# A change to a kernel

A Trainium2 kernel in raw Bass. Each change is traced through the code before it is run; then its result is given, and at the end why.

## The inputs

From the reference program:

~~~python
D_MODEL = 1024
BATCH = 1
SEQ = 512
DEPTH = 1
DA_HEADS = 8
DA_DH = 64
DA_QK = DA_HEADS * 2 * DA_DH
DA_V = DA_HEADS * 2 * DA_DH
DA_QBLOCK = 128
ROPE_THETA = 10000.0
GDN_HEADS = 8
GDN_DK = 128
GDN_DV = 128
GDN_QK = GDN_HEADS * GDN_DK
GDN_VW = GDN_HEADS * GDN_DV
GDN_CONV_DIM = 2 * GDN_QK + GDN_VW
CONV_K = 5
GDN_CHUNK = 64
N_EXPERTS = 16
EXPERT_FF = 2048
CAP_FACTOR = 2
NORM_EPS = 1e-6
IN_WIDTH = 2 * DA_QK + DA_V + GDN_CONV_DIM + GDN_VW + 4 * GDN_HEADS + 2 * D_MODEL
CHUNK = 64
BAND_PREV = 8
BAND = (BAND_PREV + 1) * CHUNK
REL_CLIP = 256
N_REL = REL_CLIP + CHUNK
W_A = D_MODEL // 2
HEAD_A = 64
H_A = W_A // HEAD_A
W_B = D_MODEL // 2
HEAD_B = 64
H_B = W_B // HEAD_B
DECAY_LORA = 64
A_LORA = 64
GATE_LORA = 128
D_FF = 4 * D_MODEL
ATT_COLS = 3 * W_A
RWKV_COLS = 3 * W_B + DECAY_LORA + A_LORA + GATE_LORA
GATE_COLS = 2 * D_MODEL
IN_COLS = ATT_COLS + RWKV_COLS + GATE_COLS
RMS_EPS = 1e-6
GN_EPS = HEAD_B * 1e-5
NEG_INF = -1e30
def setup_inputs(seed=0):
    out = dict(first_inputs(seed))
    for name, value in second_inputs(seed + 1).items():
        if name != "x":
            out[name + "_2"] = value
    return out
def setup_inputs(seed=0):
    import zlib
    import numpy as np
    out = dict(_drawn_inputs(seed))
    spreads = {}
    factors = {'gdn_norm_w': 3.597,
     'lambda_q1': 3.628,
     'lambda_k1': 8.0,
     'subln_w': 2.994,
     'norm2_w': 2.814,
     'lambda_k2': 2.856}
    for name, (base, spread) in spreads.items():
        noise = np.random.default_rng([zlib.crc32(name.encode()), seed]).standard_normal(out[name].shape)
        drawn = base * np.exp(spread * noise) if base else spread * noise
        out[name] = __import__('jax').numpy.asarray(drawn.astype(out[name].dtype))
    for name, factor in factors.items():
        out[name] = (out[name] * factor).astype(out[name].dtype)
    return out
~~~

## The kernel

This version passes the check below. Parts that the changes do not touch are left out, as marked.

~~~python
import math
from contextlib import ExitStack
import numpy as np
import concourse.bass as bass
from concourse import mybir
F32 = mybir.dt.float32
F32R = mybir.dt.float32r
ALU = mybir.AluOpType
ACT = mybir.ActivationFunctionType
AX = mybir.AxisListType
P = 128
T = 512
TC = T // P
# ... lines 14 to 19 left out
NE = 16
FF = 2048
CAP = 2 * T // NE
# ... lines 23 to 42 left out
for _name, _w in (("ident", P), ("ones", P), ("upto", P), ("from", P), ("cos", T), ("sin", T),
                  ("lev_f", P), ("lev_b", P), ("eye16", HALF), ("par", 2), ("neg_f", P), ("neg_b", P), ("slots", CAP), ("mask4", 4 * P),
# ... lines 45 to 48 left out
def shape_constants():
# ... lines 50 to 54 left out
    put("ident", np.eye(P))
# ... lines 56 to 72 left out
    put("slots", np.arange(1, CAP + 1)[None, :])
# ... lines 74 to 94 left out
CHAINS = (
# ... lines 96 to 106 left out
    "w_low 48, w2_low 65",
    "gct_out 32, ot_out 32, x2_kept 16, eg2_out 48, eg2_back 32",
    "ot_back 16, mo_once0 16, x2_back 32",
# ... lines 110 to 116 stand in the diff
    "at_scores 32, iv_step0 62, mo_used 192, iv_step3 31",
    "at_turned 32, iv_wide0 8, mo_turned 8",
    "at_pv 32, iv_mm0 24, mo_scattered 64, iv_mm3 12",
# ... lines 120 to 135 left out
    "mg_proj 32, m2_proj 26",
    "out_proj 16, o2_proj 16",
    "n1_sq 4, wab_high 1, n2_sq 4, n3_sq 4, n4_sq 4",
# ... lines 139 to 145 stand in the diff
    "ab_ln 2, iv_zero0 4, b_exp 32, iv_diag2 6",
    "ab_decays 3, iv_pt0 8, b_pt 16, iv_lt2 1",
    "at_exp 64, iv_c32_1 16, mo_tanh 32, eg2_done 6, pn1_ln 5",
# ... lines 149 to 184 left out
    "ab_gc 1, gd_rows0 32, t_kk 4",
    "ab_kd 2, gd_erows0 32, t_kp 8",
    "ab_done 2, t_ends 12",
# ... lines 188 to 196 stand in the diff
    "gc_tap 96, mo_start 4",
    "gc_silu 24, mo_pair 15",
    "gn_ss 16, mo_sel 56",
# ... lines 200 to 248 left out
def build_program(nc, a):
    ctx = ExitStack()
    with ctx:
        sbuf_at = (nc.sbuf_base + 127) // 128 * 128
        S = nc.alloc_sbuf_tensor_at("S", [P, M_LOW], F32, offset=sbuf_at)
        LOW = nc.alloc_sbuf_tensor_at("LOW", [P, M_END - M_LOW], F32, offset=sbuf_at + 4 * M_LOW)
        PS = ctx.enter_context(nc.psum_tensor("PS", [P, 8, 512], F32))
        sems = {}
        def sem(name):
            first = CHAIN_OF.get(name, (name, 0))[0]
            if first not in sems:
                sems[first] = ctx.enter_context(nc.semaphore(first))
            return sems[first]
        def count(name, value):
            return sem(name), value + CHAIN_OF.get(name, (name, 0))[1]
        def at(off, *shape):
            n = 1
            for s in shape:
                n *= s
            v = S[:, off:off + n] if off < M_LOW else LOW[:, off - M_LOW:off - M_LOW + n]
            if len(shape) == 2:
                v = v.rearrange("p (a b) -> p a b", a=shape[0])
            elif len(shape) == 3:
                v = v.rearrange("p (a b c) -> p a b c", a=shape[0], b=shape[1])
            return v
        def const(name):
            o, w = CONST[name]
            return S[:, M_CONST + o:M_CONST + o + w]
# ... lines 277 to 291 left out
        def spread(col, n):
            return col.unsqueeze(2).to_broadcast([P, col.shape[1], n])
        def every(m, k):
            return m.unsqueeze(1).to_broadcast([P, k, m.shape[1]])
        def grid(v, k):
            return v.rearrange("p (a b) -> p a b", a=k)
        ident, ones = const("ident"), const("ones")
# ... lines 299 to 305 left out
        rs = small(TC)
# ... lines 307 to 341 left out
        def load(name, src, done, value):
            where[name] = len(loads)
            loads.append((src, done, value))
# ... lines 345 to 364 left out
        def await_slot(eng, name):
            n = where[name]
            eng.wait_ge(*count(f"w_loaded{n % SLOTS}", 16 * (n // SLOTS + 1)))
# ... lines 368 to 370 left out
        def r32(v):
            first = M_LOW if v.tensor.name == LOW.name else 0
            g, o = divmod(first + v.offset - M_HT, SLOT)
# ... lines 374 to 385 left out
        def split_act(act, name):
# ... lines 387 to 390 left out
            if k >= 2:
                _, done, value = loads[where[splits[k - 2]]]
                act.wait_ge(*count(done, value))
# ... lines 394 to 408 left out
        def norm_act(act, tag, ready, weight, first=None):
            act.activation(warm, eps, ACT.Ln).then_inc(sem(tag + "_ln"), 1)
            for tc in range(TC):
                for s, v in ready:
                    if tag == "n4":
                        act.wait_ge(*count(s, v - TC + tc + 1))
                    elif tc == 0:
# ... lines 416 to 421 left out
            act.activation(rs, lnv, ACT.Exp, scale=-0.5).then_inc(sem(tag + "_r"), 1)
# ... lines 423 to 426 left out
        def first_features_act(act):
# ... lines 428 to 438 left out
            act.activation(rs, lnv, ACT.Exp, scale=-0.5).then_inc(sem("n1_r"), 1)
        def first_features_pe(pe):
            pe.wait_ge(*count("ident_in", 16))
            for tc in range(TC):
                pe.wait_ge(*count(f"x_in{tc}", 16))
                for dc in range(DC):
                    mm = pe.transpose(PS[:, dc, block_of(tc)], X[:, tc, dc * P:(dc + 1) * P], ident)
# ... lines 446 to 453 left out
        def rates_dve(dve):
            dve.wait_ge(*count("n1_rates", 1))
            dve.tensor_tensor(const("cos"), PS[:, 4, :], const("cos"), ALU.mult).then_inc(sem("n1_spread"), 1)
            dve.tensor_tensor(const("sin"), PS[:, 4, :], const("sin"), ALU.mult).then_inc(sem("n1_spread"), 1)
# ... lines 458 to 463 left out
        def norm_dve(dve, tag):
            dve.wait_ge(*count(tag + "_r", 1))
            for tc in range(TC):
                dve.tensor_scalar(diag[:, tc, :], ident, rs[:, tc:tc + 1], None, ALU.mult)\
# ... lines 468 to 473 left out
        def paired(tc, dc):
            o = 256 * (dc // 2) + dc % 2
            return X[:, tc, o:256 * (dc // 2 + 1):2]
# ... lines 477 to 483 left out
        def keep_busy(pe, bank, n, width=256):
            for _ in range(n):
                pe.matmul(PS[:, bank, 0:width], ident, const("mask4")[:, 0:width], start=True, stop=True)
        def keep_warm(pe, bank, n):
            for _ in range(n):
                pe.matmul(PS[:, bank, 256:512], ident, const("mask4")[:, 0:256], start=True, stop=True)
# ... lines 490 to 525 left out
        qk_raw = [at(A0 + o, T) for o in (0, 512, 2048, 2560)]
# ... lines 527 to 547 left out
        def attention_pe(pe):
            for p in range(16):
                if p % 2 == 0:
                    await_split(pe, ("qk", p // 2))
                if p >= 4:
                    pe.wait_ge(*count("qk_rot", p - 3))
# ... lines 554 to 558 left out
            for j in range(4):
                half, kh = divmod(j, 2)
                await_split(pe, ("v", j))
                if j == 2:
                    pe.wait_ge(*count("qk_rot", 16))
# ... lines 564 to 569 left out
                for tc in range(TC):
# ... lines 571 to 573 left out
                    if j == 2 and tc == 0:
                        pe.wait_ge(*count("ab_raw", 1))
                        pe.wait_ge(*count("v_done", 4))
                        for c in range(TC):
                            mm = pe.matmul(PS[:, 4, 32 * c:32 * c + 32], ABR[0:64, block_of(c)], const("stack")[0:64, :],
# ... lines 579 to 583 left out
            pe.matmul(PS[:, 4, 0:64], const("upto"), Gd.rearrange("p a b -> p (a b)"), start=True, stop=True)
            pe.matmul(PS[:, 4, 64:128], const("from"), Gd.rearrange("p a b -> p (a b)"), start=True, stop=True)
# ... lines 586 to 599 left out
            def turn(i):
                pe.wait_ge(*count("at_pd", i + 1))
                if i < 2:
                    pe.wait_ge(*count("ab_done", 2))
                    pe.wait_ge(*count("ab_rows", 1))
# ... lines 605 to 609 left out
            def values(i):
                h, qc = i // TC, i % TC
                pe.wait_ge(*count("at_pt", i + 1))
                if qc == 0 and h >= 2:
                    pe.wait_ge(*count("at_o", h - 1))
# ... lines 615 to 618 left out
            for s in range(A_STEPS + 3):
                if s < A_STEPS:
                    scores(s)
                if s == 1:
                    pe.wait_ge(*count("ab_gc", 1))
                    pe.transpose(PS[0:64, 4, 192:320], GC.rearrange("p d c h -> p (d c h)"), ident)\
                        .then_inc(sem("ab_turned"), 1)
# ... lines 626 to 654 left out
        def attention_act(act):
            for p in range(16):
# ... lines 657 to 661 left out
                act.activation(qk_raw[p % 4], PS[:, p % 4, :], ACT.Copy).then_inc(sem("qk_raw"), 1)
# ... lines 663 to 667 left out
                mm.then_inc(sem("qk_rot"), 1)
# ... lines 669 to 701 left out
            def squares(h):
                act.wait_ge(*count("at_o", h + 1))
# ... lines 704 to 708 left out
            for s in range(A_STEPS + 2):
                if s < A_STEPS:
                    exps(s)
                if s == 1:
                    act.wait_ge(*count("ab_turned", 1))
                    act.activation(GCT[0:64, :], PS[0:64, 4, 192:320], ACT.Copy).then_inc(sem("ab_rows"), 1)
# ... lines 715 to 741 left out
        def attention_dve(dve):
            def sine(p):
                dve.wait_ge(*count("qk_rot", p + 1))
# ... lines 745 to 748 left out
            for p in range(16):
                dve.wait_ge(*count("qk_raw", p + 1))
                dve.tensor_tensor(QK[p], qk_raw[p % 4], const("cos"), ALU.mult).then_inc(sem("qk_cos"), 1)
# ... lines 752 to 764 left out
            dve.tensor_tensor(ab, grid(PS[:, 4, 0:128], TC), spread(rs, 32), ALU.mult).then_inc(sem("ab_copied"), 1)
# ... lines 766 to 797 left out
            def mix(i):
# ... lines 799 to 801 left out
                dve.scalar_tensor_tensor(coef[:, i:i + 1], sums[:, i, 0:1], nlam, rcp[:, i, 1:2],
                                         ALU.mult, ALU.mult).then_inc(sem("at_coef"), 1)
                dve.wait_ge(*count("at_coef", i + 1))
# ... lines 805 to 808 left out
            def output(h):
                dve.wait_ge(*count("at_pv", TC * (h + 1)))
                dve.tensor_tensor(OA[:, :, h * P:(h + 1) * P], grid(PS[:, 6 + h % 2, :], TC),
                                  rcp[:, TC * h:TC * h + TC, 0:1].to_broadcast([P, TC, P]), ALU.mult)\
                    .then_inc(sem("at_o"), 1)
# ... lines 814 to 824 left out
            for h in range(AH):
                o = OA[:, :, h * P:(h + 1) * P]
                dve.tensor_tensor(o, o, spread(ors[:, :, h], P), ALU.mult).then_inc(sem("an_scaled"), 1)
# ... lines 828 to 1004 left out
        def inv_odd_corners_dve(dve, w, n):
            for k in range(4):
                q, s = quadrant(k), slice(32 * k + HALF, 32 * k + 2 * HALF)
                dve.tensor_scalar(w["C32"][1][q].rearrange("p (u c) s -> p u c s", u=HG), units(w["PT"])[q, :, :, s],
                                  const("par")[q, 1:2], None, ALU.mult).then_inc(sem(f"iv_c32_{w['l']}"), 1)
        def inv_start_dve(dve, w, n):
            dve.tensor_copy(w["W"], every(const("eye16"), 16)).then_inc(sem(f"iv_step{w['l']}"), 1)
# ... lines 1012 to 1167 left out
        def group_dve(dve, gr):
# ... lines 1169 to 1177 left out
            def scale_keys():
# ... lines 1179 to 1181 left out
                for i in range(HG):
                    t = grid(TOK[:, BACK[i], :], TC)
                    dve.tensor_tensor(t, t, spread(rnorm[:, BACK[i], :], P), ALU.mult).then_inc(sem("gn_scaled"), 1)
# ... lines 1185 to 1218 left out
        def group_pool(pool, gr):
            if gr:
                split_pool(pool, ("g", gr, 1))
            for j in range(8):
# ... lines 1223 to 1234 left out
                if j in (1, 2):
# ... lines 1236 to 1238 left out
                    pool.tensor_tensor(t, t, every(const("neg_b" if d else "neg_f"), 16), ALU.add).then_inc(sem("gd_neg"), 1)
# ... lines 1240 to 1329 left out
        def heads_pool(pool, gr):
# ... lines 1331 to 1333 left out
            for j in range(HG):
                t = grid(TOK[:, j, :], TC)
                pool.tensor_tensor(t, t, spread(rnorm[:, j, :], P), ALU.mult).then_inc(sem("gn_scaled"), 1)
# ... lines 1337 to 1423 left out
                    dve.tensor_tensor(grid(q["R"], HG), grid(PS[:, 4 * d, :], HG), heads_col(NEG_EG, d, c, gr), ALU.mult)\
                        .then_inc(sem(f"sc_t{d}"), 1)
                    dve.wait_ge(*count(f"sc_t{d}", 3 * gr + s))
                    dve.tensor_tensor(grid(q["R"], HG), grid(q["R"], HG), TOK[:, 8:12, block_of(c)], ALU.add)\
# ... lines 1428 to 1443 left out
                        dve.tensor_copy(q["S"], PS[:, 4 * d + 3, :]).then_inc(sem(f"sc_state{d}"), 1)
                        continue
                    dve.tensor_tensor(grid(q["S"], HG), grid(q["S"], HG), beta_col(GL, d, c, gr), ALU.mult)\
                        .then_inc(sem(f"sc_faded{d}"), 1)
                    dve.wait_ge(*count(f"sc_faded{d}", 2 * gr + s))
                    dve.tensor_tensor(q["S"], q["S"], PS[:, 4 * d + 3, :], ALU.add).then_inc(sem(f"sc_state{d}"), 1)
# ... lines 1450 to 1562 left out
        def merge_pe(pe):
# ... lines 1564 to 1584 left out
            def turn(half, tc):
# ... lines 1586 to 1589 left out
                elif n < 6:
# ... lines 1591 to 1593 left out
                for dc in range(4):
                    mm = pe.transpose(PS[:, n % 2, block_of(dc)], paired(tc, 4 * half + dc), ident)
                mm.then_inc(sem("n2_tp"), 1)
            def logits(tc):
                pe.wait_ge(*count("n2_first", tc + 1))
                pe.wait_ge(*count("n2_second", tc + 1))
                for dc in range(DC):
                    mm = pe.matmul(PS[:, 2, tc * NE:(tc + 1) * NE], HT[:, dc, block_of(tc)], w_r[:, dc // 2, dc % 2, :],
# ... lines 1602 to 1604 left out
            for j in range(4):
                half, kh = divmod(j, 2)
# ... lines 1607 to 1625 left out
        def merge_act(act):
# ... lines 1627 to 1655 left out
            act.activation(rs, lnv, ACT.Exp, scale=-0.5).then_inc(sem("n2_r"), 1)
        def merge_dve(dve):
# ... lines 1658 to 1683 left out
            dve.tensor_tensor(weights, weights, spread(vec("norm2", 0, DC), NE), ALU.mult).then_inc(sem("ro_weights"), 1)
# ... lines 1685 to 1755 left out
        M_MOE = M_RING
        MSLOT = DC * 512
        MSLOTS = 6
        moe_ring = [M_MOE + s * MSLOT for s in (5, 2, 0, 1, 4, 3)]
        E0 = M_MOE + MSLOTS * MSLOT
        moe_once = [E0, M_DYN + 25600, M_HT, M_LOW]
# ... lines 1762 to 1767 stand in the diff
        YE = at(E0 + 2048, D)
        SELT = at(E0 + 3072, T)
        SELT2 = at(E0 + 3584, T)
        XE = at(E0 + 4096, DC, P)
        SEL = at(E0 + 5120, TC, P)
        SELR = at(E0 + 5632, TC, P)
# ... lines 1774 to 1777 left out
        R0 = E0 + 8704
        w_r = at(R0, DC // 2, 2, NE)
        LOG = at(R0 + 128, TC, NE)
        AFF = at(R0 + 192, TC, NE)
        rmax = at(R0 + 256, TC)
        rsum = at(R0 + 260, TC)
        rrec = at(R0 + 264, TC)
# ... lines 1785 to 1790 stand in the diff
        CUM = at(E0 + 7168, T)
        MASK = at(E0 + 7680, T)
        ONE = at(E0 + 8192, T)
# ... lines 1794 to 1796 left out
        assert R0 + 480 <= M_DYN + 25600
        PAIRS = NE // 2
        def chunk_kind(k):
            e, k = divmod(k, 12)
# ... lines 1801 to 1804 left out
        def place(i, k):
            if isinstance(i, int) and i == 0:
                if k in ONCE:
                    return moe_once[ONCE[k]], f"mo_once{ONCE[k]}", 16
# ... lines 1809 to 1819 stand in the diff
            _, done, value = place(0 if is_first(i) else 1, k)
            return count(done, value if is_first(i) else i * 64 + value)
        def moe_load(eng, i, k):
            kind, e, q = chunk_kind(k)
            o, done = moe_at(isinstance(i, int), k)
# ... lines 1825 to 1829 left out
                src = src.rearrange("a p x n -> (a p) x n")
            eng.dma_start(dst, src).then_inc(sem(done), 16)
        def moe_loads(eng):
            for k in range(1, 24):
# ... lines 1834 to 1843 stand in the diff
                for k in range(24):
                    eng.wait_ge(*count("mo_used", i * 24 + (k - MSLOTS + 1)))
                    moe_load(eng, bass.ds(i, 1), k)
        def moe_sp(sp):
# ... lines 1848 to 1850 left out
            moe_loads(sp)
        def router_pe(pe):
            pe.wait_ge(*count("ro_aff", 1))
            for tc in range(TC):
# ... lines 1855 to 1860 stand in the diff
            mm.then_inc(sem("ro_turned"), 1)
# ... lines 1862 to 1867 stand in the diff
            dve.tensor_tensor(LOG, grid(PS[:, 2, 0:TC * NE], TC), spread(rs, NE), ALU.mult).then_inc(sem("ro_scaled"), 1)
            dve.wait_ge(*count("ro_scaled", 1))
            dve.tensor_reduce(rmax, LOG, AX.X, ALU.max).then_inc(sem("ro_max"), 1)
            dve.wait_ge(*count("ro_max", 1))
            dve.tensor_tensor(LOG, LOG, spread(rmax, NE), ALU.subtract).then_inc(sem("ro_shift"), 1)
            dve.wait_ge(*count("ro_exp", 1))
# ... lines 1874 to 1877 left out
            dve.tensor_tensor(AFF, AFF, spread(rrec, NE), ALU.mult).then_inc(sem("ro_aff"), 1)
            dve.memset(ONE[0:NE, :], 1.0).then_inc(sem("ro_mask"), 1)
            dve.wait_ge(*count("ro_turned", 1))
            dve.tensor_copy(ATW[0:NE, 0, :], PS[0:NE, 3, :]).then_inc(sem("ro_round"), 1)
            for r in range(CAP // 8):
                dve.wait_ge(*count("ro_round", r + 1))
                dve.max(top8[0:NE, r, :], ATW[0:NE, r % 2, :]).then_inc(sem("ro_top"), 1)
                dve.wait_ge(*count("ro_top", r + 1))
                dve.match_replace(ATW[0:NE, (r + 1) % 2, :], top8[0:NE, r, :], ATW[0:NE, r % 2, :], -1.0)\
                    .then_inc(sem("ro_round"), 1)
            dve.wait_ge(*count("ro_round", CAP // 8 + 1))
# ... lines 1889 to 1899 stand in the diff
            with eng.Fori(1, PAIRS - 1) as i:
                body(i)
            body(PAIRS - 1)
        def is_first(i):
            return isinstance(i, int) and i == 0
        def is_last(i):
            return isinstance(i, int) and i == PAIRS - 1
# ... lines 1907 to 1913 stand in the diff
                    mm = pe.matmul(out, paired(tc, dc), SELR[:, tc, :], start=(tc == 0), stop=(tc == TC - 1))
                return mm
            def gather(i):
                pe.wait_ge(*count("mo_sel", i * 7 + 3))
                for dc in range(DC):
                    mm = gather_block(gathered(dc), dc)
                    if dc % 4 == 3:
                        mm.then_inc(sem("mo_gathered"), 1)
            def gate_up(i, e, m, q):
                k = 12 * e + 4 * m + q
                w = at(moe_at(is_first(i), k)[0], 2, FF)
                pe.wait_ge(*moe_landed(i, k))
                for r in range(2):
                    for g in range(2):
                        for c in range(2):
                            mm = pe.matmul(PS[c * CAP:(c + 1) * CAP, 2 + 2 * m + g, :],
                                           XE[:, 2 * q + r, e * CAP:(e + 1) * CAP],
                                           w[:, r, 1024 * g + 512 * c:1024 * g + 512 * c + 512],
# ... lines 1932 to 1940 stand in the diff
                        pe.wait_ge(*count("mo_x", 2 * q))
                        gate_up(0, 0, 0, q - 1)
            def turn_down(i, e):
                for g in range(2):
# ... lines 1945 to 1947 left out
                    for t in range(4):
                        mm = pe.transpose(PS[:, n % 2, t * P:(t + 1) * P], HTOK2[n % 2][:, t:T:4], ident)
                    mm.then_inc(sem("mo_hturned"), 1)
                pe.wait_ge(*count("mo_y", i * 4))
                for f in range(FF // P):
                    k = 12 * e + 8 + f // 4
                    w = at(moe_at(is_first(i), k)[0], 4, D)
# ... lines 1955 to 1957 left out
                    for half in range(2):
                        c = half if e == 0 else 1 - half
                        mm = pe.matmul(PS[c * CAP:(c + 1) * CAP, 6 + half, :], HE[e][:, f, :],
                                       w[:, f % 4, 512 * half:512 * half + 512],
                                       start=(f == 0), stop=(f == FF // P - 1))
                    if f % 4 == 3:
                        mm.then_inc(sem("mo_used"), 1)
# ... lines 1965 to 1972 left out
            def last_scatter():
# ... lines 1974 to 1984 left out
                for dc in (6, 7):
                    for tc in range(TC):
                        mm = pe.transpose(PS[:, dc, block_of(tc)], X[:, tc, block_of(dc)], ident)
                    mm.then_inc(sem("n3_tp"), 1)
            def first_turns(tc):
                pe.wait_ge(*count("mo_acc", 8 * (PAIRS - 1) + 2 * (tc + 1)))
                for dc in range(6):
                    mm = pe.transpose(PS[:, dc, block_of(tc)], X[:, tc, block_of(dc)], ident)
                    if tc == TC - 1:
                        mm.then_inc(sem("n3_tp"), 1)
            def body(i):
                pe.wait_ge(*count("mo_x", i * 8 + 8))
                gates(i, 0)
                if not is_first(i):
# ... lines 1999 to 2001 left out
                pe.wait_ge(*count("mo_sel", i * 7 + 7))
                for b, sel in enumerate((SELW, SELW2)):
                    for tc in range(TC):
                        mm = pe.transpose(PS[:, b, tc * P:(tc + 1) * P], sel[:, tc, :], ident)
# ... lines 2006 to 2012 left out
            def gates(i, e):
                pe.wait_ge(*count("mo_h", i * 4 + 2 * e))
                for m in range(2):
# ... lines 2016 to 2022 stand in the diff
            pe.wait_ge(*count("mo_he", 4 * PAIRS))
            last_scatter()
        def experts_act(act):
            def take(i):
                for dc in range(DC):
                    act.wait_ge(*count("mo_gathered", dc // 2 + 1 if is_first(i) else i * 2 + 2 + (dc // 4 + 1)))
                    act.activation(XE[:, dc, :], (gathered_first if is_first(i) else gathered)(dc), ACT.Copy,
                                   scale=vec("norm2", dc)).then_inc(sem("mo_x"), 1)
            def body(i):
                for e in range(2):
                    for g in range(2):
                        n = 2 * e + g
                        act.wait_ge(*count("mo_used", i * 24 + (12 * e + 4)))
                        if n or not is_first(i):
                            act.wait_ge(*count("mo_s", i * 4 + n))
                        act.activation(ETH, PS[:, 2 + g, :], ACT.Tanh, scale=0.5).then_inc(sem("mo_tanh"), 1)
                    if e == 1 and not is_last(i):
                        act.wait_ge(*count("mo_used", i * 24 + 20))
# ... lines 2041 to 2047 left out
                    act.wait_ge(*count("mo_used", i * 24 + (12 * e + 12)))
                    if not is_first(i):
                        act.wait_ge(*count("mo_scattered", i * 8))
                    for half in range(2):
                        c = half if e == 0 else 1 - half
                        act.activation(YE[c * CAP:(c + 1) * CAP, 512 * half:512 * half + 512],
                                       PS[c * CAP:(c + 1) * CAP, 6 + half, :], ACT.Copy).then_inc(sem("mo_y"), 1)
# ... lines 2055 to 2060 left out
        def experts_dve(dve):
# ... lines 2062 to 2065 left out
            def select(i, pos, done):
                if is_first(i):
                    pair = POS
                else:
                    dve.tensor_copy(flat2(POS2), pos).then_inc(sem("mo_pair"), 1)
                    dve.wait_ge(*count("mo_pair", done + 1))
                    pair = POS2
                for e in range(2):
                    dve.tensor_tensor(SEL[:, :, e * CAP:(e + 1) * CAP], spread(pair[:, e, :], CAP),
                                      every(const("slots"), TC), ALU.is_equal).then_inc(sem("mo_sel"), 1)
                dve.wait_ge(*count("mo_sel", i * 7 + 2))
# ... lines 2077 to 2082 stand in the diff
                    x = ACCX[:, m // 2, 512 * (m % 2):512 * (m % 2) + 512]
                    dve.tensor_tensor(x, x, PS[:, m % 2, :], ALU.add).then_inc(sem("mo_acc"), 1)
            def body(i):
                dve.tensor_copy(flat2(AFH2), pair_of(AFH, i)).then_inc(sem("mo_pair"), 1)
                dve.wait_ge(*count("mo_pair", i * 2 + 1))
                dve.wait_ge(*count("mo_sel", i * 7 + 3))
                if not is_first(i):
                    dve.wait_ge(*count("mo_turned", i))
                for dst, swap in ((SELW, 0), (SELW2, 1)):
                    for e in range(2):
                        o = (e ^ swap) * CAP
                        dve.tensor_tensor(dst[:, :, o:o + CAP], SEL[:, :, e * CAP:(e + 1) * CAP],
                                          spread(AFH2[:, e, :], CAP), ALU.mult).then_inc(sem("mo_sel"), 1)
                if not is_last(i):
                    select(i + 1, flat2(POS)[:, 2 * TC:][:, bass.ts(i, 2 * TC)], i * 2 + 1)
                for e in range(2):
                    for g in range(2):
                        n = 2 * e + g
                        dve.wait_ge(*count("mo_tanh", i * 4 + (n + 1)))
                        if e or not is_first(i):
# ... lines 2103 to 2106 left out
                    dve.wait_ge(*count("mo_used", i * 24 + (12 * e + 8)))
                    for g in range(2):
                        n = 2 * e + g
                        dve.wait_ge(*count("mo_hturned", i * 4 + max(n - 1, 0)))
# ... lines 2111 to 2124 stand in the diff
            for m in range(8):
                dve.wait_ge(*count("mo_scattered", 8 * (PAIRS - 1) + m + 1))
                s = slice(512 * (m % 2), 512 * (m % 2) + 512)
                dve.tensor_tensor(X[:, m // 2, s], ACCX[:, m // 2, s], PS[:, 6 + m % 2, :], ALU.add).then_inc(sem("mo_acc"), 1)
# ... lines 2129 to 2137 left out
        def final1_act(act):
# ... lines 2139 to 2163 left out
            act.activation(rs, lnv3, ACT.Exp, scale=-0.5).then_inc(sem("n3_r"), 1)
# ... lines 2165 to 2191 left out
        def load2(name, src, dst_shape, done, value):
            where2[name] = len(loads2)
            loads2.append((src, dst_shape, done, value))
# ... lines 2195 to 2219 left out
        for hf in range(2):
            for j in range(8 * hf, 8 * hf + 8):
                load2(("u", j), cols2(a["w_up_2"], 256 * j), full, "up_proj", 2 * (j + 1))
            for j in range(8 * hf, 8 * hf + 8):
                load2(("d", j), a["w_down_2"][0, 256 * j:256 * (j + 1), :].rearrange("(f p) n -> p f n", p=P), rows2,
                      "dn_proj", j + 1)
# ... lines 2226 to 2245 left out
        def split2_act(act, name):
            await2(act, name)
            if not narrow2(name) and turn_full2[name] >= 2:
                _, _, done, value = loads2[where2[full2[turn_full2[name] - 2]]]
                act.wait_ge(*count(done, value))
# ... lines 2251 to 2271 left out
        def await2(eng, name):
            n = where2[name]
            eng.wait_ge(*count(f"w2_loaded{n % SLOTS}", 16 * (n // SLOTS + 1)))
# ... lines 2275 to 2278 left out
        def bias_dve(dve):
# ... lines 2280 to 2282 left out
            dve.tensor_copy(e[:, 0:255], r[:, 0:1].to_broadcast([H2, 255])).then_inc(sem("ext_set"), 1)
            dve.tensor_copy(e[:, 575:TOE], r[:, N_REL - 1:N_REL].to_broadcast([H2, TOE - 575])).then_inc(sem("ext_set"), 1)
# ... lines 2285 to 2309 left out
        def band_pe(pe):
# ... lines 2311 to 2334 left out
            def turn(u):
# ... lines 2336 to 2339 left out
                for d in range(2):
                    for kc in range(tc + 1):
                        mm = pe.transpose(PS[:, 4 + d, block_of(kc)], SB[:, u % 4, d, block_of(kc)], ident)
# ... lines 2343 to 2354 left out
            def early_gates(s):
                j, third = divmod(s - 1, 3)
# ... lines 2357 to 2364 left out
                for r in range(8 * third, 8 * third + 8):
                    dc, one = divmod(r, 3)
# ... lines 2367 to 2383 left out
        def band_act(act):
# ... lines 2385 to 2389 left out
            for tc in range(TC):
                act.wait_ge(*count("b_v", TC + tc + 1))
                act.activation(V2[:, tc, :], PS[:, 4 + tc, :], ACT.Copy, scale=rs[:, tc:tc + 1]).then_inc(sem("b_v_done"), 1)
# ... lines 2393 to 2478 left out
        def turn_pe(pe, n, src):
            if n >= 2:
                pe.wait_ge(*count("t_tok", n - 1 if n < 4 else n))
            for tc in range(TC):
                mm = pe.transpose(PS[:, turned_bank(n), block_of(tc)], src[:, block_of(tc)], ident)
# ... lines 2484 to 2487 left out
        def hat_turn_pe(pe, j):
            m, w = divmod(j, 2)
# ... lines 2490 to 2494 left out
        def bonus_pe(pe, m):
            pe.wait_ge(*count("t_bonus", m + 1))
            for tc in range(TC):
                mm = pe.matmul(PS[:, 5, tc * 8 + 2 * m:tc * 8 + 2 * m + 2], KP[m][:, block_of(tc)], const("pair"),
                               start=True, stop=True)
            mm.then_inc(sem("t_bonus_sum"), 1)
        def shift_pe(pe):
# ... lines 2502 to 2510 left out
            for i in range(1, 14):
# ... lines 2512 to 2524 left out
                if i == 6:
                    pe.wait_ge(*count("r_gates", 8))
                    for m in range(4):
                        pe.wait_ge(*count("t_sq", m + 1))
                        pe.matmul(PS[:, 4 + m, :], const("heads2"), KSQ[m], start=True, stop=True).then_inc(sem("t_sum"), 1)
# ... lines 2530 to 2592 left out
        def shift_dve(dve):
            def decays(m):
# ... lines 2595 to 2602 left out
                dve.tensor_tensor_scan(C, const("reset"), LW[:, m, :], 0.0, ALU.mult, ALU.add).then_inc(sem("t_cum"), 1)
# ... lines 2604 to 2607 left out
                dve.tensor_tensor(Cg, Cg, spread(cmid[:, m, :], P), ALU.subtract).then_inc(sem("t_cs"), 1)
# ... lines 2609 to 2713 left out
        def unit_mask_dve(dve, i):
            m, tc, d = unit(i)
            dve.wait_ge(*count("u_scores", i + 1))
            dve.tensor_tensor(SCO[:, :, 2 * m + d, block_of(tc)], grid(PS[:, unit_bank(i), :], 4),
                              grid(const("mask4"), 4), ALU.mult).then_inc(sem("u_masked"), 1)
# ... lines 2719 to 2896 left out
        def state_dve(dve):
# ... lines 2898 to 2910 left out
            def spreads(c):
# ... lines 2912 to 2916 left out
                dve.scalar_tensor_tensor(y, spread(gm[:, g], 64), -1.0 / 64, y, ALU.mult, ALU.add).then_inc(sem("g_cent"), 1)
# ... lines 2918 to 3051 left out
        def merge2_act(act):
# ... lines 3053 to 3055 left out
            for k in range(4):
                for m in (2, 3):
                    for name in ahead.get((k, m), ()):
                        split2_act(act, name)
                    for j in range(2):
                        g, gate = 8 * (m - 2) + 2 * k + j, MG_T[:, 2 * (m - 2) + j, :]
                        act.wait_ge(*count("m2_scaled", 4 * k + 2 * (m - 2) + j + 1))
                        act.activation(gate, gate, ACT.Tanh, scale=0.5, bias=s_gbh[:, g:g + 1]).then_inc(sem("m2_tanh"), 1)
# ... lines 3064 to 3077 left out
        def merge2_dve(dve):
            for k in range(4):
                for m in range(2):
# ... lines 3081 to 3090 left out
                    for j in range(2):
                        dve.wait_ge(*count("m2_tanh", 4 * k + 2 * m + j + 1))
# ... lines 3093 to 3124 left out
        def post_rate_dve(dve, tag, tc, roots):
            dve.wait_ge(*count(tag + "_ln", roots))
            dve.reciprocal(rs[:, tc:tc + 1], lnv[:, tc:tc + 1]).then_inc(sem(tag + "_r"), 1)
# ... lines 3128 to 3136 left out
        def ffn_pe(pe):
# ... lines 3138 to 3162 left out
            for hf in range(2):
# ... lines 3164 to 3179 left out
                for f in range(FH * hf, FH * hf + FH - 4 * hf):
# ... lines 3181 to 3194 left out
                    if f % 2 == 1:
                        mm.then_inc(sem("dn_proj"), 1)
            def last_down(piece, n):
# ... lines 3198 to 3208 left out
                if piece:
                    mm.then_inc(sem("dn_proj"), 1)
# ... lines 3211 to 3218 left out
        def ffn_act(act):
# ... lines 3220 to 3226 left out
            for hf in range(2):
# ... lines 3228 to 3233 left out
                if hf == 0:
                    act.wait_ge(*count("dn_proj", 8))
# ... lines 3236 to 3242 left out
        def ffn_dve(dve):
            norm_low_dve(dve, "n4", LOW4, "pre_ffn")
            dve.wait_ge(*count("n4_ln", 1))
            dve.reciprocal(rs, lnv).then_inc(sem("n4_r"), 1)
            norm_dve(dve, "n4")
            spread_rates_dve(dve, "n4")
            for t in range(FT):
                if t == FH:
                    dve.wait_ge(*count("dn_proj", 8))
# ... lines 3252 to 3270 left out
            for n in range(8):
                dve.wait_ge(*count("dn_proj", 14 + n + 1))
# ... lines 3273 to 3317 left out
        def block2_sp(sp):
            sp.wait_ge(*count("mo_used", 24 * PAIRS))
            for n, (src, shape, done, value) in enumerate(loads2):
# ... lines 3321 to 3351 left out
                if n == where2[("o", 3)]:
                    sp.wait_ge(*count("m2_proj", 26))
                    sp.dma_start(S[:, M_X:M_X + TC * D], x2_dram).then_inc(sem("x2_back"), 16)
                    sp.dma_start(ROWM, a["rows"][1].unsqueeze(0).to_broadcast([P, D])).then_inc(sem("x2_back"), 16)
                if n == where2[("d", 0)]:
                    sp.wait_ge(*count("pn1_x", TC))
                    sp.dma_start(ROWF, a["rows"][2].unsqueeze(0).to_broadcast([P, D])).then_inc(sem("rowf_in"), 16)
# ... lines 3359 to 3368 left out
        def _(sp):
            first = list(where)
            sp.dma_start(slot_of(first[0]), loads[0][0]).then_inc(sem("w_loaded0"), 16)
            sp.dma_start(ident, a["shape_constants"][:, 0:P]).then_inc(sem("ident_in"), 16)
# ... lines 3373 to 3379 left out
            sp.dma_start(row("lam"), lv.unsqueeze(0).to_broadcast([P, 256])).then_inc(sem("small_in"), 16)
            sp.dma_start(S[:, M_ROWS:M_ROWS + 32], a["dt_a"].unsqueeze(0).to_broadcast([P, 32])).then_inc(sem("small_in"), 16)
# ... lines 3382 to 3384 left out
            for n, (src, done, value) in enumerate(loads):
                if n == where[("g", 0, 2)]:
                    sp.wait_ge(*count("ext_set", 3))
                    sp.dma_start(toe_dram.rearrange("h (p x) -> h p x", p=P)[:, :, 0:TOE],
                                 EXT[0:H2, :].unsqueeze(1).to_broadcast([H2, P, TOE])).then_inc(sem("ext_out"), 16)
                    sp.wait_ge(*count("ab_rows", 1))
# ... lines 3391 to 3413 left out
                if n == where[("o", 2)]:
                    for name, value in FREE[0]:
                        sp.wait_ge(*count(name, value))
# ... lines 3417 to 3504 left out
~~~

## The check

Each version is built for the chip and then run in the instruction-level simulator with its race detector on. The run must end, and the outputs must be finite and agree with the reference within bounds. A version can fail by a data race, a semaphore race, a deadlock, NaN or inf, wrong values, a read of memory that it has not written, or a refusal by the build. The simulator fills memory that was never written with NaN and refuses most reads of bytes that still belong to an earlier tile.

## Change 1, to the kernel above

~~~diff
--- before.py
+++ after.py
@@ -110,7 +110,7 @@
     "x_back 16, mo_once1 16, stored 80",
     "n1_tp 8, n2_tp 8, n3_tp 8, n4_tp 8",
     "qk_proj 16, iv_c32_0 16, ro_logits 1, iv_c32_3 8, up_proj 32",
-    "qk_rot 16, ab_turned 1, ro_turned 2, dn_proj 22",
+    "qk_rot 16, ab_turned 1, ro_turned 3, dn_proj 22",
     "v_proj 16, iv_c16_0 2, mo_gathered 18, eg2_proj 6",
     "ab_proj 2, b_qk 8, iv_c32_2 8, up_hi 32",
     "ab_cum 1, iv_rows0 16, mo_hturned 32, b_v 8, iv_c16_2 1, up_lo 32",
@@ -139,7 +139,7 @@
     "n1_ln 2, n2_ln 2, n3_ln 1, n4_ln 1",
     "n1_r 1, ab_raw 1, n2_r 1, n3_r 1",
     "n1_ht 8, n2_first 4, n3_ht 8, n4_ht 8",
-    "qk_raw 16, ab_rows 1, ro_exp 1, m2_tanh 16",
+    "qk_raw 16, ab_rows 1, ro_exp 2, m2_tanh 16",
     "v_done 8, iv_asm0 20, mo_x 64, o2_copied 8",
     "lam_exp 1, iv_diag0 12, b_qk_done 8, iv_low2 5, pn2_ln 4",
     "ab_exp 2, iv_lt0 2, mo_he 32, b_v_done 4, iv_asm2 10",
@@ -188,9 +188,9 @@
     "at_max 32, gd_rows1 32, ro_aff 1",
     "at_negmax 32, gd_erows1 32, ro_round 9",
     "at_rcp 32, ro_top 8, iv_asm3 10",
-    "at_coef 32, ro_mask 3, iv_diag3 6",
+    "at_coef 32, ro_mask 2, iv_diag3 6",
     "at_pd 32, ro_slot 1, iv_rows3 8",
-    "at_o 8, ro_pos 2, iv_low3 5",
+    "at_o 8, ro_pos 3, iv_low3 5",
     "ot_low 2, t_cs 8",
     "an_scaled 8, t_bonus 4",
     "pads 1, t_max 4",
@@ -1762,6 +1762,8 @@
         ONCE = {0: 3, 3: 0, 7: 1, 9: 2}
         RING0 = (1, 2, 4, 5, 6, 8)
         FIRST = MSLOTS + len(ONCE)
+        AGAIN = {FIRST: 0, FIRST + 7: 9, FIRST + 8: FIRST}
+        RING2 = FIRST + len(AGAIN) + MSLOTS
         FREE = ((("mg_proj", 28),), (("mg_proj", 30),), (("mg_proj", 30),), (("mg_proj", 30),), (("out_proj", 12),),
                 (("out_proj", 16),), (("out_proj", 16),), (("out_proj", 16),), (("out_proj", 16),), (("ro_logits", 1),))
         HE = [at(E0 + 1024 * e, FF // P, CAP) for e in range(2)]
@@ -1785,6 +1787,7 @@
         top8 = at(R0 + 272, 8, 8)
         POS = at(R0 + 336, NE, TC)
         AFH = at(R0 + 400, NE, TC)
+        PICK = at(R0 + 272, TC, NE)
         POS2 = at(R0 + 464, 2, TC)
         AFH2 = at(R0 + 472, 2, TC)
         ATW = at(E0 + 4096, 2, T)
@@ -1809,11 +1812,14 @@
                 if k < FIRST:
                     p = RING0.index(k)
                     return moe_ring[p], f"mo_in{p}", 16
-                p, t = (k - FIRST) % MSLOTS, (k - FIRST) // MSLOTS
-                return moe_ring[p], f"mo_in{p}", 16 * (t + 2)
-            p = (k - FIRST) % MSLOTS
-            held = 1 + len(range(FIRST + p, 24, MSLOTS))
-            return moe_ring[p], f"mo_in{p}", 16 * (held - 4 + k // MSLOTS + 1)
+                if k in AGAIN:
+                    o, done, value = place(0, AGAIN[k])
+                    return o, done, value + 16
+                if k < RING2:
+                    return moe_ring[k - FIRST - 1], f"mo_in{k - FIRST - 1}", 32
+                return moe_ring[k - RING2], f"mo_in{k - RING2}", 48
+            p, t = divmod(k + 24 - RING2, MSLOTS)
+            return moe_ring[p], f"mo_in{p}", 16 * (t + 3 - 24 // MSLOTS)
         def moe_at(first, k):
             return place(0 if first else 1, k)[0:2]
         def moe_landed(i, k):
@@ -1834,10 +1840,12 @@
                 if k < FIRST:
                     for name, value in FREE[k]:
                         eng.wait_ge(*count(name, value))
-                elif k < FIRST + MSLOTS:
-                    eng.wait_ge(*count("mo_used", RING0[k - FIRST] + 1))
+                elif k in AGAIN:
+                    eng.wait_ge(*count("mo_used", AGAIN[k] + 1))
+                elif k < RING2:
+                    eng.wait_ge(*count("mo_used", RING0[k - FIRST - 1] + 1))
                 else:
-                    eng.wait_ge(*count("mo_used", k - MSLOTS + 1))
+                    eng.wait_ge(*count("mo_used", k - RING2 + FIRST + 2))
                 moe_load(eng, 0, k)
             eng.dma_start(NORMF, a["rows"][0].unsqueeze(0).to_broadcast([P, D])).then_inc(sem("router_in"), 16)
             with eng.Fori(1, PAIRS) as i:
@@ -1855,6 +1863,10 @@
                 mm = pe.transpose(PS[0:NE, 3, tc * P:(tc + 1) * P], AFF[:, tc, :], ident)
             mm.then_inc(sem("ro_turned"), 1)
             keep_busy(pe, 5, 26)
+            pe.wait_ge(*count("ro_mask", 2))
+            for tc in range(TC):
+                mm = pe.transpose(PS[:, 4, tc * NE:(tc + 1) * NE], MASK[0:NE, tc * P:(tc + 1) * P], ident[0:NE, 0:NE])
+            mm.then_inc(sem("ro_turned"), 1)
             pe.wait_ge(*count("ro_slot", 1))
             for tc in range(TC):
                 mm = pe.transpose(PS[:, 3, tc * NE:(tc + 1) * NE], CUM[0:NE, tc * P:(tc + 1) * P], ident[0:NE, 0:NE])
@@ -1862,6 +1874,8 @@
         def router_act(act):
             act.wait_ge(*count("ro_shift", 1))
             act.activation(AFF, LOG, ACT.Exp).then_inc(sem("ro_exp"), 1)
+            act.wait_ge(*count("ro_turned", 2))
+            act.activation(PICK, grid(PS[:, 4, 0:TC * NE], TC), ACT.Copy).then_inc(sem("ro_exp"), 1)
         def router_dve(dve):
             dve.wait_ge(*count("n2_r", 1))
             dve.wait_ge(*count("ro_logits", 1))
@@ -1889,11 +1903,11 @@
             dve.tensor_scalar(MASK[0:NE, :], ATW[0:NE, 0, :], 0.0, None, ALU.is_lt).then_inc(sem("ro_mask"), 1)
             dve.wait_ge(*count("ro_mask", 2))
             dve.tensor_tensor_scan(CUM[0:NE, :], ONE[0:NE, :], MASK[0:NE, :], 0.0, ALU.mult, ALU.add)\
-                .then_inc(sem("ro_mask"), 1)
-            dve.wait_ge(*count("ro_mask", 3))
-            dve.tensor_tensor(CUM[0:NE, :], CUM[0:NE, :], MASK[0:NE, :], ALU.mult).then_inc(sem("ro_slot"), 1)
-            dve.wait_ge(*count("ro_turned", 2))
-            dve.tensor_copy(POS.rearrange("p e t -> p t e"), grid(PS[:, 3, 0:TC * NE], TC)).then_inc(sem("ro_pos"), 1)
+                .then_inc(sem("ro_slot"), 1)
+            dve.wait_ge(*count("ro_exp", 2))
+            dve.wait_ge(*count("ro_turned", 3))
+            dve.tensor_tensor(POS.rearrange("p e t -> p t e"), PICK, grid(PS[:, 3, 0:TC * NE], TC), ALU.mult)\
+                .then_inc(sem("ro_pos"), 1)
             dve.wait_ge(*count("ro_pos", 1))
         def over_pairs(eng, body):
             body(0)
@@ -1907,7 +1921,7 @@
         def gathered(dc):
             return PS[:, dc // 4, (dc % 4) * P:(dc % 4 + 1) * P]
         def gathered_first(dc):
-            return PS[:, (0, 1, 6, 7)[dc // 2], (dc % 2) * P:(dc % 2 + 1) * P]
+            return PS[:, (0, 1, 6, 7)[dc % 4], (dc // 4) * P:(dc // 4 + 1) * P]
         def experts_pe(pe):
             def gather_block(out, dc):
                 for tc in range(TC):
@@ -1932,9 +1946,16 @@
                                            start=(q == 0 and r == 0), stop=(q == 3 and r == 1))
                 mm.then_inc(sem("mo_used"), 1)
             def first_gate():
-                pe.wait_ge(*count("mo_sel", 3))
+                pe.wait_ge(*count("ro_pos", 2))
+                for h in range(2):
+                    if h:
+                        pe.wait_ge(*count("mo_sel", 3))
+                    for dc in range(2):
+                        for tc in (2 * h, 2 * h + 1):
+                            mm = pe.matmul(gathered_first(dc), paired(tc, dc), SELR[:, tc, :], start=(tc == 0), stop=(tc == TC - 1))
+                mm.then_inc(sem("mo_gathered"), 1)
                 for q in range(5):
-                    if q < 4:
+                    if 0 < q < 4:
                         gather_block(gathered_first(2 * q), 2 * q)
                         gather_block(gathered_first(2 * q + 1), 2 * q + 1).then_inc(sem("mo_gathered"), 1)
                     if q:
@@ -2016,7 +2037,7 @@
                     if not (is_first(i) and e == 0 and m == 0):
                         for q in range(4):
                             gate_up(i, e, m, q)
-            keep_busy(pe, 5, 4)
+            keep_busy(pe, 5, 1)
             pe.wait_ge(*count("ro_pos", 1))
             first_gate()
             over_pairs(pe, body)
@@ -2077,6 +2098,18 @@
                 if not is_first(i):
                     dve.wait_ge(*count("mo_gathered", i * 2 + 2))
                 dve.tensor_tensor(SELR, SEL, spread(rs, P), ALU.mult).then_inc(sem("mo_sel"), 1)
+            def select_first():
+                def by_slot(t, h):
+                    return t[:, 2 * h:2 * h + 2, :].rearrange("p t (e c) -> p t e c", e=2)
+                for h in range(2):
+                    pos = POS[:, 0:2, 2 * h:2 * h + 2].rearrange("p e t -> p t e").unsqueeze(3).to_broadcast([P, 2, 2, CAP])
+                    slots = const("slots").unsqueeze(1).unsqueeze(1).to_broadcast([P, 2, 2, CAP])
+                    dve.tensor_tensor(by_slot(SEL, h), pos, slots, ALU.is_equal).then_inc(sem("mo_sel"), 1)
+                    if h == 0:
+                        dve.wait_ge(*count("mo_sel", 1))
+                        dve.tensor_tensor(SELR[:, 0:2, :], SEL[:, 0:2, :], spread(rs[:, 0:2], P), ALU.mult).then_inc(sem("ro_pos"), 1)
+                dve.wait_ge(*count("mo_sel", 2))
+                dve.tensor_tensor(SELR[:, 2:4, :], SEL[:, 2:4, :], spread(rs[:, 2:4], P), ALU.mult).then_inc(sem("mo_sel"), 1)
             def accumulate(i):
                 for m in range(8):
                     dve.wait_ge(*count("mo_scattered", i * 8 + (m + 1)))
@@ -2111,14 +2144,14 @@
                         dve.tensor_tensor(HTOK2[g], ES[g], PS[:, 4 + g, :], ALU.mult).then_inc(sem("mo_h"), 1)
                     if e == 0 and not is_first(i):
                         accumulate(i - 1)
-                    if e == 0 and is_first(i):
-                        dve.wait_ge(*count("mo_used", FIRST))
+                    if e == 1 and is_first(i):
+                        dve.wait_ge(*count("mo_used", FIRST + 8))
                         for tc in range(TC):
                             dve.tensor_copy(ACCX[:, tc, :], X[:, tc, :]).then_inc(sem("mo_start"), 1)
                         dve.wait_ge(*count("mo_start", TC))
-            select(0, None, None)
+            select_first()
             dve.tensor_scalar(AFH.rearrange("p e t -> p t e"), AFF, 0.5, None, ALU.mult).then_inc(sem("ro_pos"), 1)
-            dve.wait_ge(*count("ro_pos", 2))
+            dve.wait_ge(*count("ro_pos", 3))
             over_pairs(dve, body)
             dve.wait_ge(*count("router_in", 32))
             dve.wait_ge(*count("mo_gathered", 2 * PAIRS + 2))
~~~

### Trace

1. Inventory, in diff order.
   - CHAINS totals: ro_turned 2→3, ro_exp 1→2, ro_mask 3→2, ro_pos 2→3.
   - New AGAIN and RING2 constants.
   - PICK view at R0+272.
   - `place`: pair-0 chunks from 10 on, and the formula for all later pairs (ring slots, mo_in values).
   - `moe_loads`: pair-0 waits on mo_used.
   - router_pe: MASK transposes into bank 4.
   - router_act: copy of bank 4 into PICK.
   - router_dve: raw scan in CUM, then POS = PICK * bank 3.
   - gathered_first: banks 0, 1, 6, 7 by dc % 4.
   - first_gate: dc 0 and 1 split into two halves of tc; keep_busy 4→1.
   - select_first: SEL/SELR by halves.
   - ACCX copy: moved to e == 1, waiting for mo_used 18.

2. Chain totals against increments. ro_turned: AFF, MASK and CUM transposes give 3. ro_exp: Exp and PICK give 2. ro_mask: ONE memset and MASK give 2. ro_pos: POS, first SELR half and AFH give 3. All four agree with the new totals.

3. Does PICK overwrite live data? It covers R0+272..336, exactly top8 (64 words). ACT writes it after `ro_turned` 2. PE reaches that after `ro_mask` 2, and DVE produces MASK after waiting for the last `ro_round`, so top8's readers are done. AFF, POS and AFH lie outside.

4. Router values. The scan computes 1*state + MASK, a running count. Its transpose times the transposed mask is the slot number or 0, as before. DVE waits for `ro_exp` 2 and `ro_turned` 3 before the multiply, whose only PSUM operand is bank 3. ACT reads bank 4 while PE writes bank 3, so the banks differ. MASK has a `ro_mask` 2 wait on PE, and CUM has `ro_slot` 1. The transposes take 16 partitions with a 16x16 identity and yield [128, 16].

5. First selection. SEL halves bring mo_sel to 1 and 2. The first SELR half follows a wait for mo_sel 1 and makes ro_pos 2. The second follows mo_sel 2 and makes mo_sel 3. PE reads SELR[:, 0:2] after ro_pos 2 and [:, 2:4] after mo_sel 3. Shapes are [P,2,2,64] on all three operands, with P=128 columns split as e, c. The order holds.

6. First gather. dc 0 goes to bank 0 and dc 1 to bank 1, so the interleaved open groups do not share a zero region. At q=1, dc 2 and 3 go to banks 6 and 7, followed by a wait for mo_x 2. At q=2, dc 4 and 5 return to banks 0 and 1, after ACT has copied dc 0 and 1. At q=3, dc 6 and 7 use banks 6 and 7 after mo_x 4. mo_gathered rises 1+3 = 4, which matches ACT's dc // 2 + 1.

7. Pair-0 loads. FIRST = 6+4 = 10, AGAIN = {10:0, 17:9, 18:10}, RING2 = 10+3+6 = 19.
   - k=10: moe_once[3], value 32, waits for mo_used 1.
   - k=11..16: rings 0..5, value 32, waits RING0+1 = 2,3,5,6,7,9.
   - k=17: moe_once[2], value 32, waits for mo_used 10. k=18: moe_once[3], value 48, waits for mo_used 11.
   - k=19..23: rings 0..4, value 48, waits 12..16. Ring 0 held chunk 11, whose use makes 12; ring 4 held chunk 15, whose use makes 16.
   Every pair-0 overwrite follows its previous reader.

8. Later pairs. The new lines are `p, t = divmod(k + 24 - RING2, MSLOTS)` and `return moe_ring[p], f"mo_in{p}", 16 * (t + 3 - 24 // MSLOTS)`. divmod gives the quotient first, so is p really the ring position? With argument k+5:
   - k=0: divmod(5,6) = (0,5), p=0, t=5, value 64.
   - k=1..6: p=1, t=0..5.
   - k=7..12: p=2. k=13..18: p=3. k=19..23: p=4.
   Ring 5 is never used, and six successive chunks share ring 1. The rotation after pair 0 needs the remainder as position: k=0 in ring 5, which holds chunk 16 and needs count 48 = 64-16. The names are reversed.

9. Does a wait in the loader cover that? In the loop the wait is `mo_used, i * 24 + (k - MSLOTS + 1)`. For i=1, k=0 it is 24-5 = 19. That proves chunks 0..18 used. The DMA then writes moe_ring[0], where pair 0's chunk 19 lives (step 7). PE's gate_up for chunk 19 reads those bytes and raises mo_used to 20 only on its last matmul. Nothing orders this DMA write with those reads.
   - Next, i=1, k=1 waits for mo_used 20 and writes ring 1, where chunk 20 is still to be read (done at 21).
   - i=1, k=2 waits for 21 and writes ring 1 again. No completion of k=1's DMA is awaited. The Trainium skill's DMA page says two DMAs are not ordered by sharing a queue or engine; only the completion semaphore orders them. This is write against write on the same bytes.

10. Semaphore consequences. PE at pair 1 waits for mo_in0 >= 1*64 + 64 = 128. mo_in0 has 48 from pair 0 (chunks 1, 11, 19) plus 16 for k=0, so 64. A further increment needs i=2, k=0, which waits for mo_used 43, while PE stands at 24. PE would never proceed. Also, PE's wait mo_in0 >= 48 for chunk 19 could be joined by increments of the early k=0 DMA, a semaphore hazard of the same origin. Both come from the swapped names and follow the unordered write.

11. ACCX copy. It now waits for mo_used 18, that is chunk 17 at M_HT. ACCX's address is left out; its 4096 words are one slot, and the old wait of 10 matched chunk 9 in M_HT. No finding rests on it.

12. Weighing. The router, first selection and pair-0 reloads hold. The later-pair placement swaps quotient and remainder. The unordered load into ring 0 against the reads of chunk 19 is issued near the end of pair 0, before PE reaches the unreachable wait for 128. No schedule orders that pair of accesses. The forecast is a data race reported first, with the hang at pair 1 as the runner-up.

Verdict before the run: it fails with a data race (chance of passing: 2 in 100).

### Result

The version failed with a data race.

~~~text
RaceCondition: Single-core race (core 0)
WRITE(S_49) without proper synchronization with prior op READ(S_49) which is PE instruction #4352, but this WRITE is only synchronized with PE instructions through #4351. The current op is SDMA packets on HWDGE queue of SP (qSPDynamicHW) engines 0,1,2,3,4,5,6,7,8,9,10,11,12,13,14,15 (#100 on engine 0).
Prior Instruction I-5553 :  PE Matmult wait:S[mo_in0]>=48 out=[dt.float32@PS_set+2048:[[4096, 64], [1, 512]]] in=[dt.float32@S_49_set+34328:[[52760, 128], [1, 512]], dt.float32@S_49_set+43352:[[52760, 128], [1, 64]]] start_tensor_calc=False stop_tensor_calc=False tile_size=(128, 64) tile_position=(0, 0) 
Current Instruction I-254 :  SP DMACopy out=[dt.float32@S_49_set+34328:[[52760, 128], [1, 4096]], R64[SP_bcreg0_lo:SP_bcreg0_hi]] in=[dt.float32@in_w_gate_set:R[SP_tmp_252][[4096, 128], [1, 4096]], R64[SP_bcreg0_lo:SP_bcreg0_hi]] queue=qSPDynamicHW mode=Copy oob_is_err=True cce_op=AluOpType.bypass single_packet=False ant_dge_precooked=True  update:S[mo_in0]+=16
~~~

## Trying a fix

Step 8 found the swapped names and step 9 this race. The PE matmul #4352, waiting for mo_in0>=48, reads chunk 19 at S_49+34328, and the SP DMACopy that updates mo_in0 overwrites that address. The quotient must go to t and the remainder to p.

~~~diff
--- before.py
+++ after.py
@@ -1819,5 +1819,5 @@
                     return moe_ring[k - FIRST - 1], f"mo_in{k - FIRST - 1}", 32
                 return moe_ring[k - RING2], f"mo_in{k - RING2}", 48
-            p, t = divmod(k + 24 - RING2, MSLOTS)
+            t, p = divmod(k + 24 - RING2, MSLOTS)
             return moe_ring[p], f"mo_in{p}", 16 * (t + 3 - 24 // MSLOTS)
         def moe_at(first, k):
~~~

Chunk 0 then takes ring 5, whose chunk 16 is used before count 19. Chunks 1 to 6 take rings 0 to 5, each freed by its loader wait. Every ring gains 64 per pair; at pair 1, ring 0 reaches 64 and ring 5 reaches 48. The new risks are the constant -16 for chunk 0 and left-out totals of mo_in and mo_once. Both look small, so a pass is likely. Chance of passing: 93 in 100.

The patched version passed the check.

The run confirms that the patched version passes the check; it was not run on a chip. The patch cures the fault: remainder and quotient each get their own place, and loader waits and the changed reload order stay as they were. It gives up no overlap and no part of the change, and no other printed place needs the same mending. The pass clears the forecast's doubt about left-out totals for the check only.

## Why change 1 failed

The message's rule decides: a write must be ordered after the earlier reads of the same bytes. The loader's `mo_used` wait counts the chunk six places back, so it protects a ring slot only if the slot's previous chunk lies at least six places back, which a rotation through the six slots gives. Before the change `(k - FIRST) % MSLOTS` gave that rotation. Without it, on a chip chunk 19's weights can be overwritten before they are read; the later wait of pair 1 cannot be met by the code (not run).

The trace in hindsight. Steps 8 and 9 decided it, and they hold. Step 10's hang and mixed increments, and step 9's two loads into ring 1, were not reached by the run. The patched version has none of them, since consecutive chunks take different rings and the counts fit.

Step 11 rested on the left-out `ACCX` address, with its overlap with `M_HT` inferred. The patched version keeps those lines and passes, which settles that doubt for the check.

To carry over. When a ring's placement formula is rewritten, put the first chunks of the steady loop through it with real numbers. Compare the slot's last reader with the loader's wait, and the landing count with the increments that slot receives.
